# A change to a kernel

A Trainium2 kernel in Tile for eight cores. Each change is traced through the code before it is run; then its result is given, and at the end why.

## The inputs

From the reference program:

~~~python
D_MODEL = 1024
BATCH = 1
SEQ = 1024
DEPTH = 1
CTX_LEN = 256
GRID_W = 64
A_CHUNK = 2 * GRID_W
A_WIDTH = D_MODEL
A_GROUPS = 8
A_GROUP_DIM = A_WIDTH // A_GROUPS
GLA_HEADS = 4
GLA_DK = D_MODEL // 2
GLA_DV = D_MODEL
GLA_HEAD_K = GLA_DK // GLA_HEADS
GLA_HEAD_V = GLA_DV // GLA_HEADS
GLA_GATE_RANK = 16
GLA_TAU = 16.0
GLA_CHUNK = 64
N_EXPERTS = 16
N_EXPERT_GROUPS = 4
EXPERTS_PER_GROUP = N_EXPERTS // N_EXPERT_GROUPS
TOP_K = 2
D_EXPERT = 3 * D_MODEL // 2
MOE_BLOCK = 128
EPS = 1e-6
IN_SIZES = (2 * A_WIDTH, GLA_DK, GLA_DK, GLA_DV, GLA_DV, GLA_GATE_RANK, GLA_GATE_RANK, 2 * D_MODEL)
IN_COLS = sum(IN_SIZES)
kernel_name = "hybrid_gmlp_gla_moe_diffusion_block"
_drawn_inputs = setup_float32
def setup_float32(seed: int = 0) -> dict:
    key = jax.random.key(0)
    ks = iter(jax.random.split(key, 32))
    nrm = lambda shape, std: jax.random.normal(next(ks), shape, jnp.float32) * std
    L = DEPTH
    return {
        "x": nrm((BATCH, SEQ, D_MODEL), 1.0),
        "c": nrm((BATCH, D_MODEL), 1.0),
        "ctx": nrm((BATCH, CTX_LEN, D_MODEL), 1.0),
        "c_ctx": nrm((D_MODEL,), 1.0),
        "w_mod": nrm((L, D_MODEL, 6 * D_MODEL), 0.5 * D_MODEL ** -0.5),
        "b_mod": nrm((L, 6 * D_MODEL), 0.01),
        "g_norm1": 1.0 + nrm((L, D_MODEL), 0.01),
        "g_norm2": 1.0 + nrm((L, D_MODEL), 0.01),
        "w_in": nrm((L, D_MODEL, IN_COLS), D_MODEL ** -0.5),
        "w_gate2": nrm((L, 2, GLA_GATE_RANK, GLA_DK), GLA_GATE_RANK ** -0.5),
        "b_gate2": nrm((L, 2, GLA_DK), 0.1),
        "gla_norm_g": 1.0 + nrm((L, GLA_DV), 0.01),
        "sgu_ln_g": 1.0 + nrm((L, A_WIDTH), 0.01),
        "sgu_ln_b": nrm((L, A_WIDTH), 0.01),
        "sgu_w": nrm((L, A_GROUPS, A_CHUNK, A_CHUNK), A_CHUNK ** -0.5),
        "sgu_b": 1.0 + nrm((L, A_GROUPS, A_CHUNK), 0.01),
        "w_branch_a": nrm((L, A_WIDTH, D_MODEL), A_WIDTH ** -0.5),
        "w_branch_b": nrm((L, GLA_DV, D_MODEL), GLA_DV ** -0.5),
        "b_branch": nrm((L, 2 * D_MODEL), 0.01),
        "w_out": nrm((L, D_MODEL, D_MODEL), D_MODEL ** -0.5),
        "w_router": nrm((D_MODEL, N_EXPERTS), D_MODEL ** -0.5),
        "b_router": nrm((N_EXPERTS,), 0.01),
        "w_exp_gate": nrm((L, N_EXPERTS, D_MODEL, D_EXPERT), D_MODEL ** -0.5),
        "w_exp_up": nrm((L, N_EXPERTS, D_MODEL, D_EXPERT), D_MODEL ** -0.5),
        "w_exp_down": nrm((L, N_EXPERTS, D_EXPERT, D_MODEL), D_EXPERT ** -0.5),
        "g_final": 1.0 + nrm((D_MODEL,), 0.01),
    }
def setup_float32(seed=0):
    import zlib
    import numpy as np
    out = dict(_drawn_inputs(seed))
    spreads = {}
    factors = {'ctx': 3.81,
     'c_ctx': 5.384,
     'g_norm1': 5.775,
     'g_norm2': 18.203,
     'b_gate2': 4.632,
     'gla_norm_g': 99.708,
     'sgu_ln_g': 94.17,
     'sgu_ln_b': 92.332,
     'sgu_b': 64.0,
     'b_branch': 28.855,
     'b_router': 33.769,
     'g_final': 168.021}
    for name, (base, spread) in spreads.items():
        noise = np.random.default_rng([zlib.crc32(name.encode()), seed]).standard_normal(out[name].shape)
        drawn = base * np.exp(spread * noise) if base else spread * noise
        out[name] = __import__('jax').numpy.asarray(drawn.astype(out[name].dtype))
    for name, factor in factors.items():
        out[name] = (out[name] * factor).astype(out[name].dtype)
    return out
def setup_inputs():
    return {k: jnp.asarray(v).astype(jnp.bfloat16) for k, v in setup_float32(0).items()}
~~~

## The kernel

This version passes the check below.

~~~python
import math
from concourse import mybir
import concourse.bass as bass
from concourse.kernels.custom_comms.mesh import (
    tile_mesh_allgather_device,
    tile_mesh_alltoall_device,
)
BF = mybir.dt.bfloat16
F32 = mybir.dt.float32
I32 = mybir.dt.int32
U32 = mybir.dt.uint32
ALU = mybir.AluOpType
ACTF = mybir.ActivationFunctionType
AXL = mybir.AxisListType
AX = ("core_a", "core_b", "hbm")
RG = [list(range(8))]
EPS = 1e-6
CAP = 192
OV = 64
K = 1024
def input_shard_spec():
    return {
        "x": (None, AX, None),
        "ctx": (None, AX, None),
        "gla_norm_g": (None, AX),
        "w_exp_gate": (None, AX, None, None),
        "w_exp_up": (None, AX, None, None),
        "w_exp_down": (None, AX, None, None),
    }
def kernel(tc, ins, outs):
    nc = tc.nc
    V, S, G, T, SY = nc.vector, nc.scalar, nc.gpsimd, nc.tensor, nc.sync
    sp = tc.sbuf_pool(name="small", bufs=1)
    bp = tc.sbuf_pool(name="big", bufs=1)
    pp = tc.psum_pool(name="ps", bufs=8)
    dp = tc.tile_pool(name="dram", bufs=1, space=bass.MemoryType.DRAM)
    with sp as sp, bp as bp, pp as pp, dp as dp:
        cnt = [0]
        def small(shape, dt=F32, name=None):
            cnt[0] += 1
            return sp.tile(shape, dt, name=name or f"sm{cnt[0]}")
        def big(shape, dt, off, name):
            return bp.tile(shape, dt, offset=int(off * K), name=name)
        def ps(shape, dt=F32):
            cnt[0] += 1
            return pp.tile(shape, dt, name=f"ps{cnt[0]}", tag="ps")
        def rsqrt(out, src, eps=EPS, steps=3):
            shp = [src.shape[0], src.shape[1]]
            v, t = small(shp), small(shp)
            V.tensor_scalar(v[:], src, eps, None, op0=ALU.add)
            yi = out.bitcast(I32)
            V.tensor_scalar(yi, v[:].bitcast(I32), 1, None, op0=ALU.logical_shift_right)
            V.tensor_scalar(yi, yi, -1.0, float(0x5F3759DF), op0=ALU.mult, op1=ALU.add)
            V.tensor_scalar(v[:], v[:], -0.5, None, op0=ALU.mult)
            for _ in range(steps):
                V.tensor_tensor(t[:], out, out, op=ALU.mult)
                V.tensor_tensor(t[:], t[:], v[:], op=ALU.mult)
                V.scalar_tensor_tensor(out, t[:], 1.5, out, op0=ALU.add, op1=ALU.mult)
        def ag(out, in_, stream=None):
            tile_mesh_allgather_device(tc, out, in_, "R p f -> S p R f", replica_groups=RG, stream=stream)
        def split(hi, lo, src):
            S.copy(hi, src)
            V.tensor_tensor(lo, src, hi, op=ALU.subtract)
        def acc(out, pairs, first=True, last=True):
            n = len(pairs)
            for i, (l, r) in enumerate(pairs):
                T.matmul(out, lhsT=l, rhs=r, start=(first and i == 0), stop=(last and i == n - 1))
        order_sp = tc.manual_schedule(engines={mybir.EngineType.SP})
        order_sp.__enter__()
        pid = SY.partition_id()
        hd = pid // 2
        cvec = small([128, 2, 8], BF)
        SY.dma_start(out=cvec[:, 0], in_=ins["c"][0].rearrange("(p k) -> p k", k=8))
        SY.dma_start(out=cvec[:, 1], in_=ins["c_ctx"].rearrange("(p k) -> p k", k=8))
        rows = small([64, 128], BF)
        SY.dma_start(out=rows[24:30], in_=ins["b_mod"][0].rearrange("(s q) -> s q", q=1024)[:, bass.ds(pid * 128, 128)])
        S.dma_start(out=rows[0:8], in_=ins["g_norm1"][0].rearrange("(r p) -> r p", p=128))
        wmod = big([128, 6, 8, 128], BF, 118, "wmod")
        wm = ins["w_mod"][0].rearrange("(p k) f -> p k f", k=8)
        xt = big([128, 1024], BF, 130, "xt")
        ct = big([32, 1024], BF, 132, "ct")
        for m in (1, 0):
            SY.dma_start(out=wmod[:, m], in_=wm[:, :, bass.ds(pid * 128 + 1024 * m, 128)])
        S.dma_start(out=xt[:], in_=ins["x"][0])
        S.dma_start(out=ct[:], in_=ins["ctx"][0])
        S.dma_start(out=rows[8:16], in_=ins["g_norm2"][0].rearrange("(r p) -> r p", p=128))
        S.dma_start(out=rows[16:24], in_=ins["g_final"].rearrange("(r p) -> r p", p=128))
        S.dma_start(out=rows[32:33], in_=ins["gla_norm_g"][0].rearrange("(r p) -> r p", p=128))
        SY.dma_start(out=rows[30:31], in_=ins["b_branch"][:, bass.ds(pid * 128, 128)])
        SY.dma_start(out=rows[31:32], in_=ins["b_branch"][:, bass.ds(pid * 128 + 1024, 128)])
        SY.dma_start(out=rows[33:35], in_=ins["b_gate2"][0, :, bass.ds(hd * 128, 128)])
        wi = ins["w_in"][0].rearrange("(k p) f -> p k f", p=128)
        wlr = small([128, 8, 32], BF, "wlr")
        SY.dma_start(out=wlr[:], in_=wi[:, :, 5120:5152])
        winK = big([128, 8, 128], BF, 166, "winK")
        winVV = big([128, 2, 8, 128], BF, 168, "winVV")
        winQ = big([128, 8, 128], BF, 172, "winQ")
        winU = big([128, 8, 128], BF, 174, "winU")
        winB2 = big([128, 3, 8, 128], BF, 176, "winB2")
        def wcols(dst, c0):
            SY.dma_start(out=dst, in_=wi[:, :, bass.ds(c0, 128)])
        wcols(winK[:], hd * 128 + 2560)
        wcols(winVV[:, 0], pid * 128 + 3072)
        def load_mod2():
            for m in range(2, 6):
                SY.dma_start(out=wmod[:, m], in_=wm[:, :, bass.ds(pid * 128 + 1024 * m, 128)])
        wg2 = small([64, 2, 128], BF)
        V.memset(wg2[:], 0.0)
        for d in range(2):
            for a in range(2):
                SY.dma_start(out=wg2[32 * a + 16 * d : 32 * a + 16 * d + 16, d], in_=ins["w_gate2"][0, d, :, bass.ds(hd * 128, 128)])
        ones = small([128, 128], BF, "ones")
        G.memset(ones[:], 1.0)
        ident = small([128, 128], BF, "ident")
        G.affine_select(out=ident[:], in_=ones[:], pattern=[[1, 128]], compare_op=ALU.is_equal, fill=0.0, base=0, channel_multiplier=-1)
        ones_f = small([128, 128], F32, "ones_f")
        G.memset(ones_f[:], 1.0)
        ident_f = small([128, 128], F32, "ident_f")
        V.tensor_copy(ident_f[:], ident[:])
        mask = small([128, 2, 128], BF, "mask")
        G.affine_select(out=mask[:, 0], in_=ones[:], pattern=[[1, 128]], compare_op=ALU.is_ge, fill=0.0, base=0, channel_multiplier=-1)
        G.memset(mask[0:64, 0, 64:128], 0.0)
        G.affine_select(out=mask[:, 1], in_=ones[:], pattern=[[-1, 128]], compare_op=ALU.is_ge, fill=0.0, base=0, channel_multiplier=1)
        G.memset(mask[64:128, 1, 0:64], 0.0)
        tri = small([128, 128], BF, "tri")
        G.affine_select(out=tri[:], in_=ones[:], pattern=[[1, 128]], compare_op=ALU.is_ge, fill=0.0, base=-1, channel_multiplier=-1)
        o256 = small([128, 1], F32, "o256")
        G.memset(o256[:], 1.0 / 256)
        o1024 = small([128, 1], BF, "o1024")
        G.memset(o1024[:], 1.0 / 1024)
        iota = small([128, CAP], F32, "iota")
        G.iota(iota[:], pattern=[[1, CAP]], base=0, channel_multiplier=0, allow_small_or_imprecise_dtypes=True)
        rmask = big([128, 1280], BF, 160.5, "rmask")
        G.memset(rmask[:], 1.0)
        G.memset(rmask[:].rearrange("p (n c) -> p n c", c=64)[:, :, 0:1], 0.0)
        epsb = small([128, 1])
        G.memset(epsb[:], EPS)
        pcol = small([128, 1])
        G.iota(pcol[:], pattern=[[0, 1]], base=0, channel_multiplier=1, allow_small_or_imprecise_dtypes=True)
        rcol = small([128, 8])
        G.iota(rcol[:], pattern=[[1, 8]], base=0, channel_multiplier=0, allow_small_or_imprecise_dtypes=True)
        prc = small([128, 8, 2], BF, "prc")
        V.tensor_copy(prc[:, :, 0:1], pcol[:].unsqueeze(1).broadcast_to([128, 8, 1]))
        V.tensor_copy(prc[:, :, 1], rcol[:])
        io16u, eid = small([128, 16], U32), small([128, 2], U32)
        G.iota(io16u[:], pattern=[[1, 16]], base=0, channel_multiplier=0)
        V.tensor_copy(eid[:], io16u[:, bass.ds(V.partition_id() * 2, 2)])
        io16 = small([128, 16], F32)
        G.iota(io16[:], pattern=[[1, 16]], base=0, channel_multiplier=0, allow_small_or_imprecise_dtypes=True)
        thr = small([128, 16], F32)
        G.iota(thr[:], pattern=[[OV, 16]], base=CAP, channel_multiplier=0, allow_small_or_imprecise_dtypes=True)
        Mp = small([128, 15, 2], BF, "Mp")
        G.memset(Mp[:], 0.0)
        th = small([128, 2, 8])
        S.activation(th[:], cvec[:], ACTF.Exp, scale=-1.0)
        V.tensor_scalar(th[:], th[:], 1.0, None, op0=ALU.add)
        V.reciprocal(th[:], th[:])
        sc = small([128, 8, 4], BF, "sc")
        scv = sc[:].rearrange("p k c -> p c k")
        V.tensor_tensor(th[:], th[:], cvec[:], op=ALU.mult)
        V.tensor_copy(scv[:, 0:2], th[:])
        V.tensor_tensor(scv[:, 2:4], th[:], scv[:, 0:2], op=ALU.subtract)
        pv = ps([128, 64], BF)
        T.transpose(pv[:, :35], rows[0:35], ident[0:35, 0:35])
        vec = small([128, 35], F32, "vec")
        V.tensor_copy(vec[:], pv[:, :35])
        def modpart(m0, m1):
            n = m1 - m0
            pm = ps([128, n, 4])
            for m in range(m0, m1):
                for k in range(8):
                    T.matmul(pm[:, m - m0], lhsT=wmod[:, m, k], rhs=sc[:, k], start=(k == 0), stop=(k == 7))
            mine = small([128, n, 2], F32)
            V.tensor_tensor(mine[:], pm[:, :, 0:2], vec[:, 24 + m0 : 24 + m1].unsqueeze(2).broadcast_to([128, n, 2]), op=ALU.add)
            V.tensor_tensor(mine[:], mine[:], pm[:, :, 2:4], op=ALU.add)
            mv_ = small([128, 8, n, 2], F32)
            ag(mv_[:].rearrange("p r a b -> p r (a b)"), mine[:].rearrange("p a b -> p (a b)"))
            return mv_
        mod1 = modpart(0, 2)
        xT = small([128, 8, 128], BF, "xT")
        junk = big([128, 1024], F32, 134, "junk")
        ss = small([128, 2])
        V.memset(ss[:], 1024.0)
        own = ((xt, 128, 0), (ct, 32, 1))
        for (src, n, col) in own:
            S.activation(junk[:n], src[:], ACTF.Square, accum_out=ss[:n, col : col + 1])
        V.tensor_scalar(ss[:], ss[:], 1.0 / 1024, None, op0=ALU.mult)
        rr = small([128, 2])
        rsqrt(rr[:], ss[:])
        xr = []
        for (src, n, col) in own:
            dg = big([n, 128], F32, 138 + 0.5 * col, f"dg{col}")
            V.tensor_scalar(dg[:], ident_f[:n], rr[:n, col : col + 1], None, op0=ALU.mult)
            pt = ps([128, 8, n], BF)
            for k in range(8):
                T.transpose(pt[:, k], src[:, k * 128 : (k + 1) * 128], ident[:n, :n])
            xsb = xT if col == 0 else big([128, 8, n], BF, 139, "xTc")
            S.copy(xsb[:], pt[:])
            prb = ps([128, n])
            T.matmul(prb[:], lhsT=ones_f[:n], rhs=dg[:, :n], start=True, stop=True)
            xr_ = big([128, 8, n], F32, 142 + 4 * col, f"xr{col}")
            V.tensor_tensor(xr_[:], xsb[:], prb[:].unsqueeze(1).broadcast_to([128, 8, n]), op=ALU.mult)
            xr.append(xr_)
        A = small([128, 8, 2])
        V.scalar_tensor_tensor(
            A[:], mod1[:, :, 1], 1.0, vec[:, 0:8].unsqueeze(2).broadcast_to([128, 8, 2]), op0=ALU.add, op1=ALU.mult
        )
        hsx = big([128, 2, 8, 128], BF, 176, "hsx")
        hsc = big([128, 8, 2, 32], BF, 172, "hsc")
        h32 = big([128, 8, 128], F32, 147, "h32")
        c32 = big([128, 8, 32], F32, 151, "c32")
        hx_hi = big([128, 8, 8, 128], BF, 0, "hx_hi")
        hx_lo = big([128, 8, 8, 128], BF, 16, "hx_lo")
        hcx = big([128, 8, 8, 2, 32], BF, 32, "hcx")
        hT = [hx_hi, hx_lo]
        V.tensor_tensor(c32[:], xr[1][:], A[:, :, 1:2].broadcast_to([128, 8, 32]), op=ALU.mult)
        V.tensor_tensor(c32[:], c32[:], mod1[:, :, 0, 1:2].broadcast_to([128, 8, 32]), op=ALU.add)
        V.tensor_copy(hsc[:, :, 0], c32[:])
        V.tensor_tensor(hsc[:, :, 1], c32[:], hsc[:, :, 0], op=ALU.subtract)
        ag(hcx[:].rearrange("p r k a t -> p r (k a t)"), hsc[:].rearrange("p k a t -> p (k a t)"), stream="c")
        for k in range(8):
            if k < 6:
                S.activation(hsx[:, 0, k], xr[0][:, k], ACTF.Identity, scale=A[:, k, 0:1], bias=mod1[:, k, 0, 0:1])
            else:
                V.tensor_scalar(hsx[:, 0, k], xr[0][:, k], A[:, k, 0:1], mod1[:, k, 0, 0:1], op0=ALU.mult, op1=ALU.add)
        ag(hx_hi[:].rearrange("p r k t -> p r (k t)"), hsx[:, 0].rearrange("p k t -> p (k t)"), stream="b")
        for k in range(8):
            V.tensor_scalar(h32[:, k], xr[0][:, k], A[:, k, 0:1], mod1[:, k, 0, 0:1], op0=ALU.mult, op1=ALU.add)
        V.tensor_tensor(hsx[:, 1], h32[:], hsx[:, 0], op=ALU.subtract)
        KA = [(k, a) for k in range(8) for a in range(2)]
        plr = ps([32, 160])
        acc(plr[:, 0:128], [(wlr[:, k], hsx[:, a, k]) for k, a in KA])
        acc(plr[:, 128:160], [(wlr[:, k], hsc[:, k, a]) for k, a in KA])
        lro = small([64, 160], BF, "lro")
        V.tensor_copy(lro[0:32], plr[:])
        V.tensor_tensor(lro[32:64], plr[:], lro[0:32], op=ALU.subtract)
        lrA = big([64, 8, 160], BF, 158, "lrA")
        ag(lrA[:], lro[:], stream="d")
        ag(hx_lo[:].rearrange("p r k t -> p r (k t)"), hsx[:, 1].rearrange("p k t -> p (k t)"), stream="b")
        C_U, C_R, C_GB, C_GA = winU, winB2[:, 0], winB2[:, 1], winB2[:, 2]
        wcols(winQ[:], hd * 128 + 2048)
        wcols(winVV[:, 1], pid * 128 + 1024)
        for i, base in enumerate((4096, 6176, 5152)):
            wcols(winB2[:, i], pid * 128 + base)
        wcols(winU[:], pid * 128)
        load_mod2()
        def wload(nm, off):
            w = big([128, 8, 1024], BF, off, nm)
            for j in range(4):
                SY.dma_start(
                    out=w[:, 2 * j : 2 * j + 2],
                    in_=ins[nm][0].rearrange("(k p) f -> p k f", p=128)[:, 2 * j : 2 * j + 2],
                )
            return w
        def eload(nm_, e, off):
            n = 12 if nm_ == "w_exp_down" else 8
            w = big([128, n, 12288 // n], BF, off, f"{nm_}{e}")
            src = ins[nm_][0, e].rearrange("(k p) f -> p k f", p=128)
            for j in range(0, n, 2):
                SY.dma_start(out=w[:, j : j + 2], in_=src[:, j : j + 2])
            return w
        sgw = big([128, 8, 128], BF, 102, "sgw")
        SY.dma_start(out=sgw[:], in_=ins["sgu_w"][0].rearrange("g t s -> t g s"))
        wab = [wload("w_branch_a", 142)]
        sgb = small([1, 8, 128], BF, "sgb")
        SY.dma_start(out=sgb[:], in_=ins["sgu_b"][0:1])
        lng = big([128, 1024], BF, 114, "lng")
        SY.dma_start(out=lng[:], in_=ins["sgu_ln_g"].broadcast_to([128, 1024]))
        lnb = big([128, 1024], BF, 116, "lnb")
        SY.dma_start(out=lnb[:], in_=ins["sgu_ln_b"].broadcast_to([128, 1024]))
        wr = small([128, 8, 16], BF, "wr")
        SY.dma_start(out=wr[:], in_=ins["w_router"].rearrange("(k p) e -> p k e", p=128))
        br = small([1, 16], BF, "br")
        SY.dma_start(out=br[:], in_=ins["b_router"].rearrange("(a e) -> a e", a=1))
        gate0 = eload("w_exp_gate", 0, 118)
        qT = big([128, 1024], F32, 60, "qT")
        kT = big([128, 1280], F32, 64, "kT")
        v = big([128, 10, 128], F32, 69, "v")
        sndA = big([128, 8, 256], F32, 40, "sndA")
        sndB = big([128, 8, 384], F32, 48, "sndB")
        hTc = big([128, 8, 2, 8, 32], BF, 182, "hTc")
        def half(a, h, k):
            return hT[a][:, 4 * h : 4 * h + 4, k]
        for a2 in range(2):
            V.tensor_copy(hTc[:, :, a2].rearrange("p k r t -> p r k t"), hcx[:, :, :, a2])
        pkc = ps([128, 256])
        acc(pkc[:], [(winK[:, k], hTc[:, k, a2].rearrange("p r t -> p (r t)")) for k, a2 in KA])
        S.copy(kT[:, 0:256], pkc[:])
        for j in range(2):
            p = ps([128, 128])
            acc(p[:], [(hTc[:, k, a, 4 * j : 4 * j + 4].rearrange("p r t -> p (r t)"), winVV[:, 0, k]) for k, a in KA])
            S.copy(v[:, j], p[:])
        pkq = [ps([128, 512]) for _ in range(4)]
        for a in range(2):
            for i, p in enumerate(pkq):
                pass
                acc(p[:], [((winK, winQ)[i // 2][:, k], half(a, i % 2, k)) for k in range(8)], first=(a == 0), last=(a == 1))
        for i, p in enumerate(pkq):
            if i < 2:
                S.copy(kT[:, 256 + 512 * i : 768 + 512 * i], p[:])
            else:
                V.tensor_copy(qT[:, 512 * (i - 2) : 512 * (i - 2) + 512], p[:])
        qb = small([128, 1], F32, "qb")
        V.memset(qb[:], -0.5 * math.log(128.0))
        a0 = big([128, 2, 1280], F32, 74, "a0")
        zm = big([128, 2, 1280], F32, 84, "zm")
        for d in range(2):
            bg = vec[:, 33 + d : 34 + d]
            for j, (t0, n) in enumerate(((0, 256), (256, 512), (768, 512))):
                p = ps([128, 512])
                rhs = lrA[:, :, 128:160] if j == 0 else lrA[:, 4 * j - 4 : 4 * j, 0:128]
                T.matmul(p[:, :n], lhsT=wg2[:, d], rhs=rhs, start=True, stop=True)
                S.activation(a0[:, d, t0 : t0 + n], p[:, :n], ACTF.Abs, bias=bg)
                V.tensor_scalar(zm[:, d, t0 : t0 + n], p[:, :n], bg, 0.0, op0=ALU.add, op1=ALU.min)
        S.activation(a0[:], a0[:], ACTF.Exp, scale=-1.0)
        for d in range(2):
            S.activation(a0[:, d], a0[:, d], ACTF.Ln, bias=1.0)
        b = big([128, 2, 1280], F32, 74, "b")
        for d in range(2):
            V.tensor_tensor(zm[:, d], zm[:, d], a0[:, d], op=ALU.subtract)
            if d == 0:
                V.tensor_tensor_scan(b[:, d], rmask[:], zm[:, d], 0.0, op0=ALU.mult, op1=ALU.add)
            else:
                V.tensor_tensor_scan(b[:, d, ::-1], rmask[:], zm[:, d, ::-1], 0.0, op0=ALU.mult, op1=ALU.add)
        dl = small([128, 2, 20], F32, "dl")
        qi = big([128, 2, 1024], F32, 94, "qi")
        ki = big([128, 2, 1280], F32, 102, "ki")
        ks = big([128, 2, 1280], F32, 84, "ks")
        for d in range(2):
            last = 63 if d == 0 else 0
            S.activation(dl[:, d], b[:, d].rearrange("p (n c) -> p n c", c=64)[:, :, last], ACTF.Exp, scale=1.0 / 16)
            S.activation(ki[:, d], b[:, d], ACTF.Exp, scale=-1.0 / 16)
            S.activation(qi[:, d], b[:, d, 256:], ACTF.Exp, scale=1.0 / 16, bias=qb[:])
            V.tensor_tensor(ki[:, d], kT[:], ki[:, d], op=ALU.mult)
            V.tensor_tensor(qi[:, d], qT[:], qi[:, d], op=ALU.mult)
            V.tensor_tensor(
                ks[:, d].rearrange("p (n c) -> p n c", c=64),
                ki[:, d].rearrange("p (n c) -> p n c", c=64),
                dl[:, d].unsqueeze(2).broadcast_to([128, 20, 64]),
                op=ALU.mult,
            )
        pw = ps([128, 8, 128], BF)
        for g in range(8):
            T.transpose(pw[:, g], sgw[:, g], ident[:])
        sgT = big([128, 8, 128], BF, 112, "sgT")
        V.tensor_copy(sgT[:], pw[:])
        for r in range(8):
            p = ps([128, 256])
            acc(p[:], [(hT[a][:, r, k], winVV[:, :, k]) for k, a in KA])
            V.tensor_copy(v[:, 2 + r], p[:, 0:128])
            V.tensor_copy(sndA[:, r, 0:128], p[:, 128:256])
        S.activation(sndA[:, :, 0:128], sndA[:, :, 0:128], ACTF.Gelu_apprx_tanh)
        def cproj(c0, h):
            p = ps([128, 512])
            acc(p[:], [(c0[:, k], half(a, h, k)) for k, a in KA])
            return p
        hb = small([128, 3], F32, "hb")
        V.tensor_scalar(hb[:], vec[:, 30:33], 0.5, None, op0=ALU.mult)
        def gate(gi, c0, h):
            p = cproj(c0, h)
            S.activation(
                sndB[:, 4 * h : 4 * h + 4, 128 * gi : 128 + 128 * gi],
                p[:].rearrange("p (r t) -> p r t", t=128),
                ACTF.Tanh,
                scale=0.5,
                bias=hb[:, gi : gi + 1],
            )
        def rproj(h):
            p = cproj(C_R, h)
            tr = big([128, 512], F32, 32 + 2 * h, f"tr{h}")
            S.activation(tr[:], p[:], ACTF.Tanh, scale=0.5)
            V.scalar_tensor_tensor(tr[:], tr[:], 1.0, p[:], op0=ALU.add, op1=ALU.mult)
            V.tensor_scalar(
                sndB[:, 4 * h : 4 * h + 4, 256:384], tr[:].rearrange("p (r t) -> p r t", t=128), hb[:, 2:3], None, op0=ALU.mult
            )
        mod2 = modpart(2, 6)
        def md(seg, k):
            return mod2[:, k, seg - 2, 0:1]
        wrf = small([128, 8, 16], F32)
        V.tensor_copy(wrf[:], wr[:])
        pcb = ps([1, 16])
        for k in range(8):
            T.matmul(pcb[:], lhsT=md(3, k), rhs=wrf[:, k], start=(k == 0), stop=(k == 7))
        cbr = small([1, 16])
        V.tensor_tensor(cbr[:], pcb[:], br[:], op=ALU.add)
        pcb2 = ps([128, 16])
        T.matmul(pcb2[:], lhsT=ones_f[0:1], rhs=cbr[:], start=True, stop=True)
        cb = small([128, 16])
        V.tensor_copy(cb[:], pcb2[:])
        for h in range(2):
            p = cproj(C_U, h)
            S.activation(sndA[:, 4 * h : 4 * h + 4, 128:256], p[:].rearrange("p (r t) -> p r t", t=128), ACTF.Gelu_apprx_tanh)
        rcvA = big([128, 8, 256], F32, 158, "rcvA")
        tile_mesh_alltoall_device(tc, rcvA[:], sndA[:], replica_groups=RG, stream="b")
        order_sp.__exit__(None, None, None)
        order_pe = tc.manual_schedule(engines={mybir.EngineType.SP, mybir.EngineType.PE})
        order_pe.__enter__()
        ksT = big([128, 2, 10, 128], F32, 74, "ksT")
        for d in range(2):
            for (j0, n) in ((0, 4), (4, 4), (8, 2)):
                p = ps([128, 4, 128])
                for i in range(n):
                    T.transpose(p[:, i], ks[:, d, 128 * (j0 + i) : 128 * (j0 + i) + 128], ident_f[:])
                S.copy(ksT[:, d, j0 : j0 + n], p[:, :n])
        att = big([128, 2, 8, 128], F32, 60, "att")
        for d in range(2):
            for j in range(2):
                p = ps([128, 4, 128])
                for i in range(4):
                    r = 4 * j + i
                    T.matmul(p[:, i], lhsT=ki[:, d, 256 + 128 * r : 384 + 128 * r], rhs=qi[:, d, 128 * r : 128 * r + 128], start=True, stop=True)
                V.tensor_tensor(att[:, d, 4 * j : 4 * j + 4], p[:], mask[:, d].unsqueeze(1).broadcast_to([128, 4, 128]), op=ALU.mult)
        Sb = [big([128, 16, 128], F32, (102, 84)[d], f"Sb{d}") for d in range(2)]
        st = [big([128, 3, 128], F32, (110, 92)[d], f"st{d}") for d in range(2)]
        order = [list(range(20)), [3, 2, 1, 0] + list(range(19, 3, -1))]
        def state(d, i):
            return st[d][:, i - 1] if i < 4 else Sb[d][:, order[d][i] - 4]
        def steps(g):
            for d in range(2):
                kvp = ps([128, 4, 128])
                for i in range(4 * g, min(4 * g + 4, 19)):
                    c = order[d][i]
                    pr = slice(64 * (c % 2), 64 * (c % 2) + 64)
                    kv = kvp[:, i % 4]
                    T.matmul(kv, lhsT=ksT[pr, d, c // 2], rhs=v[pr, c // 2], start=True, stop=True)
                    if i == 0:
                        V.tensor_copy(state(d, 1), kv)
                    else:
                        V.scalar_tensor_tensor(state(d, i + 1), state(d, i), dl[:, d, c : c + 1], kv, op0=ALU.mult, op1=ALU.add)
        steps(0)
        rproj(0)
        steps(1)
        rproj(1)
        steps(2)
        gate(1, C_GB, 0)
        steps(3)
        gate(1, C_GB, 1)
        steps(4)
        gate(0, C_GA, 0)
        vgt = rcvA[:, :, 0:128]
        bst = small([128, 2, 6])
        mv = small([128, 2])
        for i in range(2):
            V.bn_stats(bst[:, i], vgt[:, 4 * i : 4 * i + 4])
        V.bn_aggr(mv[:], bst[:].rearrange("p a b -> p (a b)"))
        rs = small([128, 1])
        rsqrt(rs[:], mv[:, 1:2])
        V.tensor_scalar(vgt, vgt, mv[:, 0:1], rs[:], op0=ALU.subtract, op1=ALU.mult)
        V.tensor_tensor(vgt, vgt, lng[:].rearrange("p (a b) -> p a b", b=128), op=ALU.mult)
        V.tensor_tensor(vgt, vgt, lnb[:].rearrange("p (a b) -> p a b", b=128), op=ALU.add)
        vnh = big([128, 2, 8, 128], BF, 32, "vnh")
        split(vnh[:, 0], vnh[:, 1], vgt)
        osnd = big([128, 8, 128], F32, 74, "osnd")
        for j in range(2):
            p = ps([128, 4, 128])
            for i in range(4):
                r = 4 * j + i
                T.matmul(p[:, i], lhsT=v[:, 2 + r], rhs=att[:, 0, r], start=True, stop=False)
                for d in range(2):
                    for hh in range(2):
                        c = 2 * r + hh
                        T.matmul(
                            p[:, i, 64 * hh : 64 * hh + 64],
                            lhsT=Sb[d][:, c],
                            rhs=qi[:, d, 64 * c : 64 * c + 64],
                            start=False,
                            stop=False,
                            skip_group_check=True,
                        )
                T.matmul(p[:, i], lhsT=v[:, 2 + r], rhs=att[:, 1, r], start=False, stop=True)
            S.copy(osnd[:, 4 * j : 4 * j + 4], p[:])
        orc = big([128, 8, 128], F32, 78, "orc")
        tile_mesh_alltoall_device(tc, orc[:], osnd[:], replica_groups=RG, stream="c")
        AT = big([128, 2, 8, 128], BF, 36, "AT")
        for j in range(2):
            jj = slice(4 * j, 4 * j + 4)
            p = ps([128, 4, 128])
            for i in range(4):
                g = 4 * j + i
                acc(p[:, i], [(vnh[:, 0, g], sgT[:, g]), (vnh[:, 1, g], sgT[:, g]), (ones[0:1, :], sgb[:, g])])
            u = rcvA[:, jj, 128:256]
            V.tensor_tensor(u, p[:], u, op=ALU.mult)
            split(AT[:, 0, jj], AT[:, 1, jj], u)
        gate(0, C_GA, 1)
        rcvB = big([128, 8, 384], F32, 0, "rcvB")
        tile_mesh_alltoall_device(tc, rcvB[:], sndB[:], replica_groups=RG, stream="b")
        GA_, GB_, SR_ = slice(0, 128), slice(128, 256), slice(256, 384)
        wab.append(wload("w_branch_b", 44))
        wab.append(wload("w_out", 20))
        down0 = eload("w_exp_down", 0, 166)
        osq = big([128, 8, 128], F32, 64, "osq")
        S.activation(osq[:], orc[:], ACTF.Square)
        po = ps([128, 4])
        for h in range(4):
            acc(po[:, h : h + 1], [(osq[:, 2 * h + j], o256[:]) for j in range(2)])
        ro = small([128, 4])
        rsqrt(ro[:], po[:])
        dgo = big([128, 4, 128], F32, 72, "dgo")
        for h in range(4):
            V.tensor_scalar(dgo[:, h], ident_f[:], ro[:, h : h + 1], None, op0=ALU.mult)
        def lin(w, src, j):
            p = ps([128, 4, 128])
            for i in range(4):
                d = 4 * j + i
                acc(p[:, i], [(w[:, k, 128 * d : 128 * d + 128], src[:, a, k]) for k, a in KA])
            return p
        gat = big([128, 8, 128], F32, 60, "gat")
        ya = [lin(wab[0], AT, 0)]
        prb = ps([128, 4, 128])
        T.matmul(prb[:], lhsT=ones_f[:], rhs=dgo[:], start=True, stop=True)
        ya.append(lin(wab[0], AT, 1))
        BT32 = big([128, 8, 128], F32, 68, "BT32")
        V.tensor_tensor(BT32[:], orc[:], rcvB[:, :, SR_], op=ALU.mult)
        for j in range(2):
            V.tensor_tensor(BT32[:, j::2], BT32[:, j::2], prb[:], op=ALU.mult)
        BT = big([128, 2, 8, 128], BF, 82, "BT")
        split(BT[:, 0], BT[:, 1], BT32[:])
        for j in range(2):
            jj = slice(4 * j, 4 * j + 4)
            V.scalar_tensor_tensor(gat[:, jj], rcvB[:, jj, GA_], 1.0, ya[j][:], op0=ALU.add, op1=ALU.mult)
        warm = small([128, 2])
        S.activation(warm[:, 0:1], gat[:, 7, 0:1], ACTF.Exp, scale=0.0)
        yb = [lin(wab[1], BT, j) for j in range(2)]
        up0 = eload("w_exp_up", 0, 142)
        down1 = eload("w_exp_down", 1, 48)
        GT32 = big([128, 8, 128], F32, 86, "GT32")
        GT = big([128, 2, 8, 128], BF, 90, "GT")
        for j in range(2):
            jj = slice(4 * j, 4 * j + 4)
            V.scalar_tensor_tensor(GT32[:, jj], rcvB[:, jj, GB_], 1.0, yb[j][:], op0=ALU.add, op1=ALU.mult)
            V.tensor_tensor(GT32[:, jj], gat[:, jj], GT32[:, jj], op=ALU.add)
            split(GT[:, 0, jj], GT[:, 1, jj], GT32[:, jj])
        g1h = small([128, 8])
        V.tensor_scalar(g1h[:], mod2[:, :, 0, 0], 0.5, None, op0=ALU.mult)
        A2 = small([128, 8])
        V.scalar_tensor_tensor(A2[:], mod2[:, :, 2, 0], 1.0, vec[:, 8:16], op0=ALU.add, op1=ALU.mult)
        yo = [lin(wab[2], GT, j) for j in range(2)]
        x1 = small([128, 8, 128], F32, "x1")
        sq = big([128, 8, 128], BF, 102, "sq")
        hA = big([128, 8, 128], F32, 94, "hA")
        hi = big([128, 8, 128], BF, 98, "hi")
        lo = big([128, 8, 128], BF, 100, "lo")
        for j in range(2):
            jj = slice(4 * j, 4 * j + 4)
            for k in range(4 * j, 4 * j + 4):
                V.scalar_tensor_tensor(x1[:, k], yo[j][:, k % 4], g1h[:, k : k + 1], xT[:, k], op0=ALU.mult, op1=ALU.add)
                V.tensor_scalar(hA[:, k], x1[:, k], A2[:, k : k + 1], None, op0=ALU.mult)
            split(hi[:, jj], lo[:, jj], hA[:, jj])
            S.activation(sq[:, jj], x1[:, jj], ACTF.Square)
        pr2, pl, ph = ps([128, 1]), ps([128, 16]), ps([128, 8, 128], BF)
        for j in range(2):
            kk = range(4 * j, 4 * j + 4)
            acc(pr2[:], [(sq[:, k], o1024[:]) for k in kk], first=(j == 0), last=(j == 1))
            acc(pl[:], [((hi, lo)[a][:, k], wr[:, k]) for a in range(2) for k in kk], first=(j == 0), last=(j == 1))
            for k in kk:
                T.transpose(ph[:, k], hi[:, k], ident[:])
        r2 = small([128, 1])
        rsqrt(r2[:], pr2[:], steps=2)
        ag_s = big([128, 1024], BF, 12, "ag_s")
        S.activation(ag_s[:], ph[:].rearrange("p a b -> p (a b)"), ACTF.Copy, scale=r2[:])
        h2d = dp.tile([1024, 1024], BF, name="h2d")
        tile_mesh_allgather_device(tc, h2d[:], ag_s[:], "R p f -> S (R p) f", replica_groups=RG, stream="b")
        lg = small([128, 16])
        V.scalar_tensor_tensor(lg[:], pl[:], r2[:], cb[:], op0=ALU.mult, op1=ALU.add)
        nm = small([128, 1])
        V.tensor_reduce(nm[:], lg[:], axis=AXL.X, op=ALU.max, negate=True)
        pr_ = small([128, 4, 4])
        S.activation(pr_[:].rearrange("p a b -> p (a b)"), lg[:], ACTF.Exp, bias=nm[:])
        pairs = small([128, 4, 6])
        V.tensor_tensor(pairs[:, :, 0:3], pr_[:, :, 0:3], pr_[:, :, 1:4], op=ALU.add)
        V.tensor_tensor(pairs[:, :, 3:5], pr_[:, :, 0:2], pr_[:, :, 2:4], op=ALU.add)
        V.tensor_tensor(pairs[:, :, 5:6], pr_[:, :, 0:1], pr_[:, :, 3:4], op=ALU.add)
        gs = small([128, 8])
        G.memset(gs[:], -1.0)
        V.tensor_reduce(gs[:, 0:4], pairs[:], axis=AXL.X, op=ALU.max)
        gm, gi_ = small([128, 8]), small([128, 8], U32)
        V.max(gm[:], gs[:])
        V.max_index(gi_[:], gm[:], gs[:])
        gf = small([128, 1])
        V.tensor_copy(gf[:], gi_[:, 0:1])
        gneg = small([128, 4])
        V.tensor_scalar(gneg[:], io16[:, 0:4], gf[:], -3.0, op0=ALU.not_equal, op1=ALU.mult)
        pmk = small([128, 4, 4])
        V.tensor_tensor(pmk[:], pr_[:], gneg[:].unsqueeze(2).broadcast_to([128, 4, 4]), op=ALU.add)
        pf = pmk[:].rearrange("p a b -> p (a b)")
        pay = small([128, 16], U32, "pay")
        V.max(pay[:, 0:8].bitcast(F32), pf)
        V.max_index(pay[:, 8:16], pay[:, 0:8].bitcast(F32), pf)
        pall = small([128, 8, 16], U32, "pall")
        ag(pall[:], pay[:], stream="c")
        eq = small([128, 2, 8, 2], F32, "eq")
        for i in range(2):
            V.tensor_tensor(
                eq[:, i], pall[:, :, 8 + i : 9 + i].broadcast_to([128, 8, 2]), eid[:].unsqueeze(1).broadcast_to([128, 8, 2]), op=ALU.is_equal
            )
        M = Mp[:, 7:15]
        V.tensor_tensor(M, eq[:, 0], eq[:, 1], op=ALU.add)
        prk = ps([128, 8, 2])
        T.matmul(prk[:], lhsT=tri[:], rhs=M, start=True, stop=False)
        for j in range(1, 8):
            T.matmul(prk[:], lhsT=ones[:], rhs=Mp[:, 7 - j : 15 - j], start=False, stop=(j == 7))
        pc = ps([128, 8, 2])
        T.matmul(pc[:], lhsT=ones[:], rhs=M, start=True, stop=True)
        rk = small([128, 8, 2], F32, "rk")
        V.scalar_tensor_tensor(rk[:], prk[:], 1.0, M, op0=ALU.add, op1=ALU.mult)
        V.tensor_scalar(rk[:], rk[:], -1.0, None, op0=ALU.add)
        P_ = big([128, 8, 2, CAP], BF, 72, "P_")
        PT = big([128, 3, 1024], BF, 78, "PT")
        xg = big([128, 8, 2, CAP], BF, 84, "xg")
        xs = big([128, 3, 1024], BF, 0, "xs")
        hh = big([128, 2, 12, CAP], BF, 90, "hh")
        pieces = ((0, 4), (4, 2), (6, 2))
        ys = [big([128, 8, n, 128], BF, 100 + 2 * k0, f"ys{k0}") for k0, n in pieces]
        sh2 = mod2[:, :, 1, 0]
        def gather(p, xrow):
            pc_, ix = small([128, 2]), small([128, 1], I32)
            V.tensor_copy(pc_[:], p[:])
            V.scalar_tensor_tensor(ix[:], pc_[:, 1:2], 128.0, pc_[:, 0:1], op0=ALU.mult, op1=ALU.add)
            G.indirect_dma_start(
                out=xrow, out_offset=None, in_=h2d[:, :], in_offset=bass.IndirectOffsetOnAxis(ap=ix[:, 0:1], axis=0)
            )
        def slotsum(parts, rhs):
            p = ps([128, 2])
            for sl, lh, e in parts:
                for r in range(8):
                    T.matmul(p[sl], lhsT=lh(r), rhs=rhs(r, e), start=(r == 0), stop=(r == 7))
            return p
        def tok(r, e):
            return prc[:, r]
        def wt(r, e):
            return whl[:, r, e]
        swt = small([128, 4], F32, "swt")
        blocks = [[(slice(0, 128), lambda r, e=e: P_[:, r, e, 0:128], e)] for e in range(2)]
        blocks.append([(slice(64 * e, 64 * e + 64), lambda r, e=e: P_[:, r, e, 128:192], e) for e in range(2)])
        for e in range(2):
            for r in range(8):
                V.tensor_scalar(P_[:, r, e], iota[:], rk[:, r, e : e + 1], None, op0=ALU.is_equal)
            gather(slotsum(blocks[e], tok), xs[:, e])
        gather(slotsum(blocks[2], tok), xs[:, 2])
        whl = small([128, 8, 2, 2], BF, "whl")
        tv = pall[:].bitcast(F32)
        wsum, wn, we = small([128, 8]), small([128, 8, 2]), small([128, 2, 8, 2])
        V.tensor_tensor(wsum[:], tv[:, :, 0], tv[:, :, 1], op=ALU.add)
        V.reciprocal(wsum[:], wsum[:])
        V.tensor_tensor(wn[:], tv[:, :, 0:2], wsum[:].unsqueeze(2).broadcast_to([128, 8, 2]), op=ALU.mult)
        for i in range(2):
            V.tensor_tensor(we[:, i], eq[:, i], wn[:, :, i : i + 1].broadcast_to([128, 8, 2]), op=ALU.mult)
        V.tensor_tensor(we[:, 0], we[:, 0], we[:, 1], op=ALU.add)
        V.tensor_copy(whl[:, :, :, 0], we[:, 0])
        V.tensor_tensor(whl[:, :, :, 1], we[:, 0], whl[:, :, :, 0], op=ALU.subtract)
        for i in range(3):
            V.tensor_reduce(swt[:, i : i + 1], slotsum(blocks[i], wt)[:], axis=AXL.X, op=ALU.add)
        cn, cm = small([128, 2]), small([128, 1])
        V.tensor_reduce(cn[:], pc[:].rearrange("p r e -> p e r"), axis=AXL.X, op=ALU.add)
        V.tensor_tensor(cm[:], cn[:, 0:1], cn[:, 1:2], op=ALU.max)
        gt = small([128, 16])
        V.tensor_scalar(gt[:], thr[:], cm[:], None, op0=ALU.is_lt)
        nxf = small([128, 1])
        V.tensor_reduce(nxf[:], gt[:], axis=AXL.X, op=ALU.add)
        nxi = small([128, 1], I32, "nxi")
        V.tensor_copy(nxi[:], nxf[:])
        for j in range(3):
            G.memset(ys[j][:], 0.0)
        def transposed(dst, p):
            V.tensor_tensor(dst, p, sh2.unsqueeze(2).broadcast_to([128, 8, p.shape[2]]), op=ALU.add)
        def pt_block(dst, get):
            p = ps([128, 8, 128], BF)
            for r in range(8):
                for (sl, src) in get(r):
                    T.transpose(p[sl, r], src, ident[:])
            S.copy(dst, p[:].rearrange("p a b -> p (a b)"))
        for sb in range(2):
            pt_block(PT[:, sb], lambda r: [(slice(0, 128), P_[:, r, sb, 0:128])])
        pt_block(PT[:, 2], lambda r: [(slice(64 * e, 64 * e + 64), P_[:, r, e, 128:192]) for e in range(2)])
        for sb in (0, 2, 1):
            p = ps([128, 8, 128], BF)
            for d in range(8):
                T.transpose(p[:, d], xs[:, sb, 128 * d : 128 * d + 128], ident[:])
            if sb < 2:
                transposed(xg[:, :, sb, 0:128], p[:])
            else:
                for e in range(2):
                    transposed(xg[:, :, e, 128:192], p[:, :, 64 * e : 64 * e + 64])
        gate1 = eload("w_exp_gate", 1, 0)
        up1 = eload("w_exp_up", 1, 24)
        wexp = [(gate0, up0, down0), (gate1, up1, down1)]
        def gate_up(e, src, n, dst):
            for f in range(12):
                p = ps([128, 2, n])
                for i in range(2):
                    w = wexp[e][i]
                    for k in range(8):
                        T.matmul(p[:, i], lhsT=w[:, k, 128 * f : 128 * f + 128], rhs=src(k), start=(k == 0), stop=(k == 7))
                S.activation(dst(f), p[:, 0], ACTF.Silu)
                V.tensor_tensor(dst(f), dst(f), p[:, 1], op=ALU.mult)
        for e in range(2):
            gate_up(e, lambda k: xg[:, k, e], CAP, lambda f: hh[:, e, f])
        nx = nc.values_load(nxi[0:1, 0:1], min_val=0, max_val=13)
        V.tensor_scalar(rk[:], rk[:], -float(CAP - OV), None, op0=ALU.add)
        with tc.If(nx > 0):
            with tc.For_i(0, nx, 1):
                Po = big([128, 8, 2, OV], BF, 72, "Po")
                PTo = big([128, 1024], BF, 74, "PTo")
                xso = big([128, 1024], BF, 76, "xso")
                xgo = big([128, 8, 2, OV], BF, 84, "xgo")
                hho = big([128, 2, 12, OV], BF, 86, "hho")
                V.tensor_scalar(rk[:], rk[:], -float(OV), None, op0=ALU.add)
                for r in range(8):
                    for e in range(2):
                        V.tensor_scalar(Po[:, r, e], iota[:, 0:OV], rk[:, r, e : e + 1], None, op0=ALU.is_equal)
                ob = [(slice(64 * e, 64 * e + 64), lambda r, e=e: Po[:, r, e], e) for e in range(2)]
                gather(slotsum(ob, tok), xso[:])
                V.tensor_reduce(swt[:, 3:4], slotsum(ob, wt)[:], axis=AXL.X, op=ALU.add)
                pt_block(PTo[:], lambda r: [(slice(64 * e, 64 * e + 64), Po[:, r, e]) for e in range(2)])
                p = ps([128, 8, 128], BF)
                for d in range(8):
                    T.transpose(p[:, d], xso[:, 128 * d : 128 * d + 128], ident[:])
                for e in range(2):
                    transposed(xgo[:, :, e], p[:, :, 64 * e : 64 * e + 64])
                for e in range(2):
                    gate_up(e, lambda k: xgo[:, k, e], OV, lambda f: hho[:, e, f])
                yo_ = big([128, 1024], BF, 76, "yo_")
                for j, (k0, n) in enumerate(pieces):
                    cs_ = slice(128 * k0, 128 * (k0 + n))
                    p = ps([128, 128 * n])
                    for e in range(2):
                        acc(p[64 * e : 64 * e + 64], [(hho[:, e, f], wexp[e][2][:, f, cs_]) for f in range(12)])
                    V.tensor_scalar(yo_[:, cs_], p[:], swt[:, 3:4], None, op0=ALU.mult)
                    for d in range(n):
                        for th_ in range(2):
                            p = ps([128, 512])
                            dd = k0 + d
                            T.matmul(p[:], lhsT=yo_[:, 128 * dd : 128 * dd + 128], rhs=PTo[:, 512 * th_ : 512 * th_ + 512], start=True, stop=True)
                            ysl = ys[j][:, 4 * th_ : 4 * th_ + 4, d]
                            V.scalar_tensor_tensor(ysl, p[:].rearrange("p (r t) -> p r t", t=128), md(5, dd), ysl, op0=ALU.mult, op1=ALU.add)
        gfb = big([128, 1024], BF, 142, "gfb")
        SY.dma_start(out=gfb[:], in_=ins["g_final"].rearrange("(a d) -> a d", a=1).broadcast_to([128, 1024]))
        yx = big([128, 3, 1024], BF, 84, "yx")
        yr = [big([128, 8, n, 128], BF, 118 + 2 * k0, f"yr{k0}") for k0, n in pieces]
        def down(j):
            k0, n = pieces[j]
            cs_ = slice(128 * k0, 128 * (k0 + n))
            for e in range(2):
                p = ps([128, 128 * n])
                acc(p[:], [(hh[:, e, f, 0:128], wexp[e][2][:, f, cs_]) for f in range(12)])
                V.tensor_scalar(yx[:, e, cs_], p[:], swt[:, e : e + 1], None, op0=ALU.mult)
            p = ps([128, 128 * n])
            for e in range(2):
                acc(p[64 * e : 64 * e + 64], [(hh[:, e, f, 128:192], wexp[e][2][:, f, cs_]) for f in range(12)])
            V.tensor_scalar(yx[:, 2, cs_], p[:], swt[:, 2:3], None, op0=ALU.mult)
        def combine(j):
            k0, n = pieces[j]
            for d in range(n):
                for th_ in range(2):
                    p = ps([128, 512])
                    dd = k0 + d
                    acc(p[:], [(yx[:, sb, 128 * dd : 128 * dd + 128], PT[:, sb, 512 * th_ : 512 * th_ + 512]) for sb in range(3)])
                    ysl = ys[j][:, 4 * th_ : 4 * th_ + 4, d]
                    V.scalar_tensor_tensor(ysl, p[:].rearrange("p (r t) -> p r t", t=128), md(5, dd), ysl, op0=ALU.mult, op1=ALU.add)
            tile_mesh_alltoall_device(
                tc, yr[j][:].rearrange("p r k t -> p r (k t)"), ys[j][:].rearrange("p r k t -> p r (k t)"), replica_groups=RG, stream="bcd"[j]
            )
        def gather_x1(j):
            k0, n = pieces[j]
            p = ps([128, 128 * n])
            for i in range(n):
                T.matmul(p[:, 128 * i : 128 * i + 128], lhsT=x1[:, k0 + i], rhs=ident_f[:], start=(i == 0), stop=False, skip_group_check=True)
            return p
        def gather_sum(j, p):
            k0, n = pieces[j]
            for i in range(n):
                for r in range(8):
                    T.matmul(p[:, 128 * i : 128 * i + 128], lhsT=yr[j][:, r, i], rhs=ident[:], start=False, stop=False, skip_group_check=True)
            T.matmul(p[:], lhsT=ones[0:1, :], rhs=zrow[:, 0 : 128 * n], start=False, stop=True, skip_group_check=True)
            S.activation(junk2[:, 0 : 128 * n], p[:], ACTF.Square, accum_out=ssf[:, j : j + 1])
        zrow = big([1, 512], BF, 138, "zrow")
        G.memset(zrow[:], 0.0)
        junk2 = big([128, 512], F32, 134, "junk2")
        ssf = small([128, 3])
        down(0)
        combine(0)
        down(1)
        combine(1)
        down(2)
        x2 = [gather_x1(j) for j in range(3)]
        combine(2)
        S.activation(warm[:, 1:2], hh[:, 1, 11, 0:1], ACTF.Sqrt, scale=0.0, bias=1.0)
        for j in range(3):
            gather_sum(j, x2[j])
        r3 = small([128, 1])
        V.tensor_reduce(r3[:], ssf[:], axis=AXL.X, op=ALU.add)
        S.activation(r3[:], r3[:], ACTF.Sqrt, scale=1.0 / 1024, bias=epsb[:])
        V.reciprocal(r3[:], r3[:])
        ov = outs[0][0].rearrange("(r p) d -> p r d", p=128)
        for j in range(2):
            oo = big([128, 512], BF, 136 + j, f"oo{j}")
            for (k0, n), p in zip(pieces, x2):
                if k0 // 4 == j:
                    c = 128 * k0
                    V.scalar_tensor_tensor(
                        oo[:, c - 512 * j : c - 512 * j + 128 * n], p[:], r3[:], gfb[:, c : c + 128 * n], op0=ALU.mult, op1=ALU.mult
                    )
            oall = big([128, 8, 512], BF, 144 + 8 * j, f"oall{j}")
            ag(oall[:], oo[:], stream="bc"[j])
            SY.dma_start(out=ov[:, :, 512 * j : 512 * j + 512], in_=oall[:])
        order_pe.__exit__(None, None, None)
~~~

## The check

Each version is built for the chip and then run in the instruction-level simulator with its race detector on. The run must end, and the outputs must be finite and agree with the reference within bounds. A version can fail by a data race, a semaphore race, a deadlock, NaN or inf, wrong values, a read of memory that it has not written, or a refusal by the build. The simulator fills memory that was never written with NaN and refuses most reads of bytes that still belong to an earlier tile. Tile gives a tile its slot at its first write; tiles of one tag take their slots in the order in which the code first writes them, while other ready work may be reordered; a deadlock over slots is found when the kernel is built.

## Change 1, to the kernel above

~~~diff
--- before.py
+++ after.py
@@ -333,22 +333,17 @@
             S.activation(qi[:, d], b[:, d, 256:], ACTF.Exp, scale=1.0 / 16, bias=qb[:])
             V.tensor_tensor(ki[:, d], kT[:], ki[:, d], op=ALU.mult)
             V.tensor_tensor(qi[:, d], qT[:], qi[:, d], op=ALU.mult)
-            V.tensor_tensor(
+            G.tensor_tensor(
                 ks[:, d].rearrange("p (n c) -> p n c", c=64),
                 ki[:, d].rearrange("p (n c) -> p n c", c=64),
                 dl[:, d].unsqueeze(2).broadcast_to([128, 20, 64]),
                 op=ALU.mult,
             )
-        pw = ps([128, 8, 128], BF)
-        for g in range(8):
-            T.transpose(pw[:, g], sgw[:, g], ident[:])
-        sgT = big([128, 8, 128], BF, 112, "sgT")
-        V.tensor_copy(sgT[:], pw[:])
         for r in range(8):
             p = ps([128, 256])
             acc(p[:], [(hT[a][:, r, k], winVV[:, :, k]) for k, a in KA])
             V.tensor_copy(v[:, 2 + r], p[:, 0:128])
-            V.tensor_copy(sndA[:, r, 0:128], p[:, 128:256])
+            S.copy(sndA[:, r, 0:128], p[:, 128:256])
         S.activation(sndA[:, :, 0:128], sndA[:, :, 0:128], ACTF.Gelu_apprx_tanh)
         def cproj(c0, h):
             p = ps([128, 512])
@@ -392,9 +387,11 @@
             S.activation(sndA[:, 4 * h : 4 * h + 4, 128:256], p[:].rearrange("p (r t) -> p r t", t=128), ACTF.Gelu_apprx_tanh)
         rcvA = big([128, 8, 256], F32, 158, "rcvA")
         tile_mesh_alltoall_device(tc, rcvA[:], sndA[:], replica_groups=RG, stream="b")
-        order_sp.__exit__(None, None, None)
-        order_pe = tc.manual_schedule(engines={mybir.EngineType.SP, mybir.EngineType.PE})
-        order_pe.__enter__()
+        pw = ps([128, 8, 128], BF)
+        for g in range(8):
+            T.transpose(pw[:, g], sgw[:, g], ident[:])
+        sgT = big([128, 8, 128], BF, 112, "sgT")
+        S.copy(sgT[:], pw[:])
         ksT = big([128, 2, 10, 128], F32, 74, "ksT")
         for d in range(2):
             for (j0, n) in ((0, 4), (4, 4), (8, 2)):
@@ -418,11 +415,13 @@
         def steps(g):
             for d in range(2):
                 kvp = ps([128, 4, 128])
-                for i in range(4 * g, min(4 * g + 4, 19)):
+                todo = range(4 * g, min(4 * g + 4, 19))
+                for i in todo:
                     c = order[d][i]
                     pr = slice(64 * (c % 2), 64 * (c % 2) + 64)
-                    kv = kvp[:, i % 4]
-                    T.matmul(kv, lhsT=ksT[pr, d, c // 2], rhs=v[pr, c // 2], start=True, stop=True)
+                    T.matmul(kvp[:, i % 4], lhsT=ksT[pr, d, c // 2], rhs=v[pr, c // 2], start=True, stop=True)
+                for i in todo:
+                    c, kv = order[d][i], kvp[:, i % 4]
                     if i == 0:
                         V.tensor_copy(state(d, 1), kv)
                     else:
@@ -450,6 +449,9 @@
         V.tensor_tensor(vgt, vgt, lnb[:].rearrange("p (a b) -> p a b", b=128), op=ALU.add)
         vnh = big([128, 2, 8, 128], BF, 32, "vnh")
         split(vnh[:, 0], vnh[:, 1], vgt)
+        order_sp.__exit__(None, None, None)
+        order_pe = tc.manual_schedule(engines={mybir.EngineType.SP, mybir.EngineType.PE})
+        order_pe.__enter__()
         osnd = big([128, 8, 128], F32, 74, "osnd")
         for j in range(2):
             p = ps([128, 4, 128])
~~~

### Trace

1. The diff, in order.
   - `ks` product: `V.tensor_tensor` becomes `G.tensor_tensor`; operands `ks`, `ki`, `dl`.
   - The `pw`/`sgT` block leaves its place before the `r` loop; tag "ps", SBUF 102 and 112 KiB.
   - `sndA[:, r, 0:128]` is copied out of PSUM by `S.copy`.
   - `pw`/`sgT` reappear after the first alltoall, with `S.copy`; the exit of `order_sp` and the entry of `order_pe` leave that place.
   - `steps`: one loop of matmul plus V op becomes a matmul loop, then a V loop, over `kvp` (one bank).
   - `order_sp` now ends, and `order_pe` begins, after `split(vnh...)`.

2. Is the GpSimd product legal? `ks`, `ki` and `dl` come from `big` and `small`, both SBUF pools, so the ban on GpSimd touching PSUM is not met. All three are F32 with shape [128, 20, 64], `dl` through a step-0 broadcast. `ki` is written by V and read by G, and `ksT` transposes read `ks` on PE; these are tile accesses, and Tile generates the semaphores. It closes.

3. Do the two S copies hold? `sndA[:, r, 0:128]` gets 128 fp32 columns from `p[:, 128:256]`, a PSUM read that ScalarE may make. `V.tensor_copy(v[:, 2 + r], p[:, 0:128])` reads the same bank, so V and S share it. Tile serializes two engines in one bank within a tensor, so no collision follows. The Gelu over `sndA[:, :, 0:128]` still follows eight writes, r=0..7. `sgT` is written in full by `S.copy(sgT[:], pw[:])`, and its first reader is the later `acc(p[:, i], [(vnh[:, 0, g], sgT[:, g])...`. It closes.

4. Does moving `pw` form a slot cycle? `sgw` takes 8*128*2 = 2048 B at 102..104 KiB; `ki` takes 2*1280*4 = 10240 B at 102..112 KiB. The first `ki` write therefore waits for the release of `sgw`, hence for the eight `pw` transposes. `pw` now comes, in tag order, after eight `r`-loop tiles, `pm`, `pcb`, `pcb2` and the two `cproj(C_U, h)` tiles.
   Those thirteen read `hT`, `winVV`, `wmod`, `sc`, `mod2`, `wrf`, `cbr` and `winU`. None reads `ki`, `qi`, `ks` or `dl`. Their evacuations write `v`, `sndA`, `mine`, `cbr` and `cb`, again independent of `ki`. So `pw` obtains one of eight slots, `sgw` is released, `ki` is written, then `ks`, and only after that the `ksT` tiles, which follow `pw` in the tag. No cycle appears.

5. Does the alltoall in front of `pw` wait on `ki`? `rcvA` at 158..166 KiB lies over `lrA` (2560 B) and `rmask` (2560 B at 160.5). Their last readers are the gate matmuls and the two scans, which need `zm`, `a0` and `b`. None needs `ki`. Also `sgT` at 112..114 KiB touches neither `ki`, which ends at 112, nor `lng`, which starts at 114. It closes.

6. Does the later `order_pe` remove an ordering? Between the alltoall and `split`, PE is now free for Tile to reorder. Data dependencies through tiles remain, and "ps" tiles keep code order of first write. SP stays in manual order. Nothing in the printed code there issues an explicit SP load. `Sb` and `st` over `ki` and `ks` still wait for releases: `Sb0` 102..110, `st0` 110..111.5, `Sb1` 84..92, `st1` 92..93.5. The move closes on these dependencies.

7. Are the states right in the split `steps`? For g=0, d=0, `order[0][0:4]` = 0,1,2,3. The V loop writes state 1 by copy, then states 2, 3, 4, each from the one before. For g=2, i runs 8..11, and `i % 4` gives columns 0..3 again in a fresh `kvp`. For g=4, i = 16, 17, 18 gives columns 0..2. Each matmul is a single start/stop group over its own 128 columns, so a later `start=True` clears bits and not data. The values are as before.

8. What ordered the matmuls within one `kvp` before? `ps([128, 4, 128])` is 4*128*4 = 2048 B, exactly one bank. In the old loop, matmul i was followed by a V read of `kv`, and matmul i+1 wrote the same bank. Bank-level dependencies made that V read wait for matmul i, and matmul i+1 wait for that V read. Two matmuls on one `kvp` were never in flight together.
   In the new loop, `T.matmul(kvp[:, i % 4], lhsT=ksT[pr, d, c // 2], ...)` is called up to four times with no other engine between. Only PE queue order remains.

9. Does queue order suffice here? `pr = slice(64 * (c % 2), 64 * (c % 2) + 64)` gives K=64 operands. For g=0, d=0, c = 0,1,2,3 start at partitions 0, 64, 0, 64; for d=1, c = 3,2,1,0 start at 64, 0, 64, 0. For g=2, d=0, c = 8..11 gives 0, 64, 0, 64; for g=4, c = 16,17,18 gives 0, 64, 0.
   The TensorE page of the Trainium skill derives the row tile from the operands' start partition and says matmuls on different row groups run concurrently, their starts about 4 ns apart. The output is 128 partitions of one bank in every case.
   The PSUM page says that two TensorE writes from different row tiles of one tiling mode into one bank × quadrant raise the collision, and that software must synchronize them. Tile gives two TensorE instructions queue order only, which covers everything except row tiles.

10. Could another line separate them? Both loops sit in one function with nothing between consecutive `T.matmul` calls. `order_pe` no longer covers `steps`, and a reordering of PE work adds no wait between the four. The operands `ksT` and `v` are ready long before, except perhaps in the first trip, so no data wait spaces them. Disjoint columns do not help, since the rule goes by bank × quadrant. The suspicion stands.

11. Weighing. The moved transposes, the GpSimd product, the copies and the schedule boundary all close by tile dependencies. The split loop removes the V read that used to separate alternating row tiles in a bank, and it recurs in all five groups and both directions. The forecast is a PSUM bank conflict between two PE writes in `kvp`, first in `steps(0)`. The remaining doubt is whether the detector covers two writes of one engine.

Verdict before the run: it fails with a data race (chance of passing: 23 in 100).

### Result

The version failed with a data race.

~~~text
concourse.bass_interp.WorkerRaceCondition: Worker process crashed during simulation: 1 (exit code 1), 2 (exit code 1), 3 (exit code 1), 4 (exit code 1), 5 (exit code 1), 6 (exit code 1), 7 (exit code 1), 8 (exit code 1)
Worker 1 raised bass_rust.PsumBankConflict: PSUM bank conflict (core 0): PE WRITE(ps90_927) and the earlier PE WRITE(ps90_927) both use PSUM bank 0, partitions 0-31, and nothing orders them: the earlier instruction is PE instruction #814 and engine PE is only synchronized with PE instructions through #787. PSUM collision: two Tensor Engine matmuls from different row tiles (stationary operands at SBUF partitions 0 and 64, tiling mode 64x128) write the same PSUM bank quadrant (partitions 0-127 and 0-127) without ordering. The PE array runs different row tiles of one tiling mode concurrently; on  [cut]
Prior Instruction I-928 :  PE Matmult wait:S[Activation_88]>=46 out=[dt.float32@ps90_927_set:[[512, 128], [1, 128]]] in=[dt.float32@v_412_set:[[1280, 64], [1, 128]], dt.float32@ksT_865_set:[[2560, 64], [1, 128]]] start_tensor_calc=True stop_tensor_calc=True tile_size=(64, 128) tile_position=(0, 0)  layer=timed_kernel
Current Instruction I-929 :  PE Matmult out=[dt.float32@ps90_927_set+128:[[512, 128], [1, 128]]] in=[dt.float32@v_412_set+81920:[[1280, 64], [1, 128]], dt.float32@ksT_865_set+163840:[[2560, 64], [1, 128]]] start_tensor_calc=True stop_tensor_calc=True tile_size=(64, 128) tile_position=(64, 0)  layer=timed_kernel
Prior Instruction Traceback:
File "kernel.py", line 429, in kernel
steps(0)
File "kernel.py", line 422, in steps
T.matmul(kvp[:, i % 4], lhsT=ksT[pr, d, c // 2], rhs=v[pr, c // 2], start=True, stop=True)
~~~

## Trying a fix

Steps 8 to 10 found this fault. I-928 and I-929 are the first two matmuls of `steps(0)`, stationary operands at partitions 0 and 64, both writing bank 0 through `ps90_927`. A repair must give each row tile its own bank; the message is cut after "on".

~~~diff
--- before.py
+++ after.py
@@ -415,12 +415,12 @@
         def steps(g):
             for d in range(2):
-                kvp = ps([128, 4, 128])
+                kvp = [ps([128, 2, 128]) for _ in range(2)]
                 todo = range(4 * g, min(4 * g + 4, 19))
                 for i in todo:
                     c = order[d][i]
                     pr = slice(64 * (c % 2), 64 * (c % 2) + 64)
-                    T.matmul(kvp[:, i % 4], lhsT=ksT[pr, d, c // 2], rhs=v[pr, c // 2], start=True, stop=True)
+                    T.matmul(kvp[i % 2][:, i % 4 // 2], lhsT=ksT[pr, d, c // 2], rhs=v[pr, c // 2], start=True, stop=True)
                 for i in todo:
-                    c, kv = order[d][i], kvp[:, i % 4]
+                    c, kv = order[d][i], kvp[i % 2][:, i % 4 // 2]
                     if i == 0:
                         V.tensor_copy(state(d, 1), kv)
~~~

In both orders the parity of `c` alternates with `i`, so each tile takes one row tile and queue order suffices inside it. Reuse of a bank waits for the V reads. The tiles of `steps` rise from 10 to 20, four a call against eight slots, each freed by its V loop without later PSUM tiles. The remaining risk is a fault hidden behind this one, in the moved schedule boundary or the reordered PE work. Chance of passing: 85 in 100.

The patched version passed the check.

The patched version passed in the simulator, and it was not run on a chip. The patch cures the fault, since each PSUM tile of `steps`, in a bank of its own, now receives one row tile, with no wait added between the matmuls. Separate banks are one repair and not the only one, as the try has it: a wait between the matmuls also orders them, and the kernel before the change had one through the V reads. It keeps the split loop and the rest of the change. It gives up PSUM space: two tiles per direction, each padded to a bank, where one full bank served before.

## Why change 1 failed

Before the change, the V read of `kv` stood between each matmul and the next, and Tile's same-bank ordering between PE and V kept them apart. The deciding rule is the one the Trainium skill gives on its PSUM page: writes from different row tiles of one tiling mode into one bank × quadrant need ordering by software. A chip is harmed too, with error 1004 at four or more fp32 columns per matmul; here each has 128.

The trace in hindsight. Steps 8 and 9 decided it, and both hold. The pair reported lies in `steps(0)`, as step 11 forecast, and the run settles the doubt left there: the detector does cover two writes of PE. Step 4's list of operands leaves out `ones_f`, which the `pcb2` matmul reads; that tile does not depend on `ki` either. Step 10's remark that the operands are ready long before is a guess about timing, and the finding does not need it. The patched version differs from the failing one only in `steps`, so its pass agrees, in the simulator, with the closings of steps 2 to 6.

To carry over. When a loop of matmul plus evacuation is split so that matmuls are issued back to back, check the operands' start partitions: matmuls of different row tiles of one tiling mode that write one bank × quadrant need, for example, separate PSUM banks, or a wait or an explicit drain between them, since queue order does not separate them and disjoint columns do not help.
